# A change to a kernel

A Trainium2 kernel in Tile for eight cores. Each change is traced through the code before it is run; then its result is given, and at the end why.

## The inputs

From the reference program:

~~~python
D_MODEL = 1024
BATCH = 1
SEQ = 512
DEPTH = 2
GRID_W = 64
CTX_LEN = 256
N_BRANCH = 3
BRANCH_W = D_MODEL // 2
CONV_K = 31
DN_HEADS = 4
DN_HEAD_K = BRANCH_W // DN_HEADS
DN_HEAD_V = BRANCH_W // DN_HEADS
DN_CHUNK = 64
SHORT_K = 3
DA_HEADS = 4
DA_HEAD = BRANCH_W // (2 * DA_HEADS)
ROPE_BASE = 10000.0
Q_BLOCK = 128
RMS_EPS = 1e-6
LN_EPS = 1e-5
IN_WIDTHS = (BRANCH_W, BRANCH_W, BRANCH_W,
             BRANCH_W, BRANCH_W, BRANCH_W, BRANCH_W,
             2 * DN_HEADS, 2 * DN_HEADS,
             BRANCH_W, BRANCH_W, BRANCH_W, BRANCH_W,
             N_BRANCH * D_MODEL)
IN_SPLITS = tuple(sum(IN_WIDTHS[:i + 1]) for i in range(len(IN_WIDTHS) - 1))
N_IN = sum(IN_WIDTHS)
kernel_name = 'hybrid_conv_deltanet_diffattn_prefix_dit'
_drawn_inputs = setup_float32
def setup_float32(seed: int = 0) -> dict:
    key = jax.random.key(0)
    ks = jax.random.split(key, 24)
    f32 = jnp.float32
    nrm = lambda k, shape, s: jax.random.normal(k, shape, f32) * s
    dt = jnp.exp(jax.random.uniform(ks[11], (DEPTH, 2, DN_HEADS), f32, math.log(0.001), math.log(0.1)))
    return {
        'x': nrm(ks[0], (BATCH, SEQ, D_MODEL), 1.0),
        'c': nrm(ks[1], (BATCH, D_MODEL), 1.0),
        'ctx': nrm(ks[2], (BATCH, CTX_LEN, D_MODEL), 1.0),
        'c_ctx': nrm(ks[3], (D_MODEL,), 1.0),
        'w_ada': nrm(ks[4], (DEPTH, D_MODEL, 3 * D_MODEL), 0.5 * D_MODEL ** -0.5),
        'b_ada': nrm(ks[5], (DEPTH, 3 * D_MODEL), 0.01),
        'norm_g': 1.0 + nrm(ks[6], (DEPTH, D_MODEL), 0.02),
        'w_in': nrm(ks[7], (DEPTH, D_MODEL, N_IN), D_MODEL ** -0.5),
        'conv_w': nrm(ks[8], (DEPTH, CONV_K, BRANCH_W), CONV_K ** -0.5),
        'conv_b': nrm(ks[9], (DEPTH, BRANCH_W), 0.01),
        'conv_ln_g': 1.0 + nrm(ks[10], (DEPTH, BRANCH_W), 0.02),
        'conv_ln_b': nrm(ks[12], (DEPTH, BRANCH_W), 0.01),
        'dn_conv_w': nrm(ks[13], (DEPTH, SHORT_K, 3 * BRANCH_W), SHORT_K ** -0.5),
        'dn_a_log': jnp.log(jax.random.uniform(ks[14], (DEPTH, 2, DN_HEADS), f32, 1.0, 16.0)),
        'dn_dt_bias': dt + jnp.log(-jnp.expm1(-dt)),
        'dn_norm_g': 1.0 + nrm(ks[15], (DEPTH, DN_HEAD_V), 0.02),
        'da_q_norm_g': 1.0 + nrm(ks[16], (DEPTH, DA_HEAD), 0.02),
        'da_k_norm_g': 1.0 + nrm(ks[17], (DEPTH, DA_HEAD), 0.02),
        'da_lambda': nrm(ks[18], (DEPTH, 4, DA_HEAD), 0.1),
        'da_subln_g': 1.0 + nrm(ks[19], (DEPTH, 2 * DA_HEAD), 0.02),
        'w_branch': nrm(ks[20], (DEPTH, N_BRANCH, BRANCH_W, D_MODEL), BRANCH_W ** -0.5),
        'w_out': nrm(ks[21], (DEPTH, D_MODEL, D_MODEL), D_MODEL ** -0.5),
    }
def setup_float32(seed=0):
    import zlib
    import numpy as np
    out = dict(_drawn_inputs(seed))
    spreads = {}
    factors = {'b_ada': 5.97,
     'norm_g': 8.0,
     'conv_b': 8.0,
     'conv_ln_g': 8.0,
     'conv_ln_b': 8.0,
     'dn_norm_g': 8.0,
     'da_q_norm_g': 8.0,
     'da_k_norm_g': 8.0,
     'da_lambda': 4.456,
     'da_subln_g': 8.0}
    for name, (base, spread) in spreads.items():
        noise = np.random.default_rng([zlib.crc32(name.encode()), seed]).standard_normal(out[name].shape)
        drawn = base * np.exp(spread * noise) if base else spread * noise
        out[name] = jnp.asarray(drawn.astype(out[name].dtype))
    for name, factor in factors.items():
        out[name] = (out[name] * factor).astype(out[name].dtype)
    return out
def setup_inputs():
    return {k: jnp.asarray(v).astype(jnp.bfloat16) for k, v in setup_float32(0).items()}
~~~

## The kernel

This version passes the check below. Parts that the changes do not touch are left out, as marked.

~~~python
import math
import ml_dtypes
import numpy as np
import concourse.bass as bass
import concourse.tile as tile
from concourse import mybir
AF = mybir.ActivationFunctionType
ALU = mybir.AluOpType
F32 = mybir.dt.float32
BF = mybir.dt.bfloat16
H = mybir.dt.float16
I32 = mybir.dt.int32
LN2 = math.log(2.0)
P = 128
GROUP = [list(range(8))]
EPS = 1e-6
LN_EPS = 1e-5
BIG = -1.0e9
GS = ((0, 2, 256), (2, 4, 512))
PADOFF = (0, 258)
# ... lines 21 to 28 left out
def _host_consts():
# ... lines 30 to 49 left out
    for lv in range(7):
# ... lines 51 to 61 left out
    cb = np.concatenate([eye] + masks + [rt, eye64, ind2], axis=1).astype(bf)
# ... lines 63 to 69 left out
def kernel(tc, ins, outs):
# ... lines 71 to 74 left out
    cb_d = nc.inline_tensor(cb_np, name="cbst")
    cs_d = nc.inline_tensor(cs_np, name="rope")
    pid = nc.partition_id()
    sdir = pid % 2
    head = pid // 2
    import contextlib
    st = contextlib.ExitStack()
    with st:
        cp = st.enter_context(tc.sbuf_pool(name="const", bufs=1))
        wp = st.enter_context(tc.sbuf_pool(name="weights", bufs=1))
        ap = st.enter_context(tc.sbuf_pool(name="acts", bufs=1))
        sp = st.enter_context(tc.sbuf_pool(name="small", bufs=2))
        pp = st.enter_context(tc.psum_pool(name="ps", bufs=4))
        def psum(name):
            return pp.tile([P, 512], F32, name=name, tag="ps")
        def psumb(name):
            return pp.tile([P, 512], F32, name=name, tag="po", bufs=2)
        def psumc(name):
            return pp.tile([P, 512], F32, name=name, tag="pc", bufs=2)
        def psum_bf(name, dt=BF):
            return pp.tile([P, 1024], dt, name=name, tag="ps")
        V, A, G = nc.vector, nc.scalar, nc.gpsimd
        xin = ap.tile([96, 1024], BF, name="xin", tag="e1")
# ... lines 98 to 142 stand in the diff
        pr1 = cp.tile([22, P], BF, name="pr1")
        nc.sync.dma_start(
            out=pr1[0:18, :],
            in_=ins["dn_conv_w"].rearrange("l t (b x) -> (l t b) x", b=3)[:, bass.ds(head * 128, 128)],
        )
        alog = cp.tile([P, 2, 16], BF, name="alog")
# ... lines 149 to 151 left out
        pr2 = cp.tile([100, 64], BF, name="pr2")
        nc.sync.dma_start(out=pr2[0:62, :], in_=ins["conv_w"].rearrange("l k c -> (l k) c")[:, bass.ds(pid * 64, 64)])
        nc.sync.dma_start(out=pr2[62:64, :], in_=ins["da_q_norm_g"][:, :])
        nc.sync.dma_start(out=pr2[64:66, :], in_=ins["da_k_norm_g"][:, :])
        nc.sync.dma_start(out=pr2[66:68, :], in_=ins["conv_b"][:, bass.ds(pid * 64, 64)])
        nc.sync.dma_start(out=pr2[68:84, :], in_=ins["conv_ln_g"].rearrange("l (r p) -> (l r) p", p=64))
# ... lines 158 to 170 stand in the diff
            for n, nm in ((0, "wbc"), (2, "wba"), (1, "wbd")):
                t = wp.tile([P, 4, 1024], BF, name=f"{nm}{l}", tag=nm)
                dmas.append(nc.sync.dma_start(out=t[:], in_=ins["w_branch"][l, n].rearrange("(k p) n -> p k n", p=P)))
                d[nm] = t
            t = wp.tile([P, 8, 1024], BF, name=f"wo{l}", tag="wo")
# ... lines 176 to 189 stand in the diff
        identf = cp.tile([P, P], F32, name="identf")
        V.tensor_copy(identf[:], ident)
        onesf = cp.tile([P, P], F32, name="onesf")
        G.memset(onesf[:], 1.0)
        ones = cp.tile([P, P], BF, name="ones")
        G.memset(ones[:], 1.0)
# ... lines 196 to 199 left out
        def rsq(dst, src, scale, eps, name):
            p, w = src.shape[0], src.shape[1]
            xv = sp.tile([p, w], F32, name=f"rx{name}", bufs=1)
            iv = sp.tile([p, w], I32, name=f"ri{name}", bufs=1)
            V.tensor_scalar(xv[:], src, scale, eps, ALU.mult, ALU.add)
            V.tensor_scalar(iv[:], xv[:].bitcast(I32), 1, None, ALU.logical_shift_right)
            V.tensor_scalar(dst.bitcast(I32), iv[:], -1, 0x5F3759DF, ALU.mult, ALU.add)
            t = iv[:].bitcast(F32)
            for _ in range(2):
                V.tensor_tensor(t, dst, dst, ALU.mult)
                V.scalar_tensor_tensor(t, t, -0.5, xv[:], ALU.mult, ALU.mult)
                V.scalar_tensor_tensor(dst, t, 1.5, dst, ALU.add, ALU.mult)
# ... lines 212 to 261 left out
        xres = cp.tile([96, 1024], F32, name="xres")
        G.tensor_copy(xres[:], xin[:])
        ss = cp.tile([96, 4], F32, name="ss")
        for half in range(2):
            junk = sp.tile([96, 512], BF, name="junk", bufs=1)
            A.activation(junk[:], xin[:, half * 512 : half * 512 + 512], AF.Square, accum_out=ss[:, half : half + 1])
        def params():
            ps1 = psum_bf("ps_p1")
            nc.tensor.transpose(ps1[:, 0:22], pr1[:], ident[0:22, 0:22])
            nc.tensor.transpose(ps1[0:64, 32:132], pr2[:], ident[0:100, 0:100])
            V.tensor_copy(dnw[:].rearrange("p a -> p a"), ps1[:, 0:18])
            V.tensor_scalar(ogf[:, 0, :], ps1[:, 18:20], 0.5, None, ALU.mult)
            for l in range(2):
# ... lines 275 to 281 stand in the diff
                V.tensor_copy(cw[64 * ei : 64 * ei + 64, :, eo, p0 : p0 + n_], cwv[:, :, k0 : k0 + 2 * n_ - 1 : 2])
            for l in range(2):
                V.tensor_copy(dtb[:, l : l + 1], alog[:, 1, bass.ds(sdir * 4 + head + 8 * l, 1)])
                V.tensor_copy(nega[:, l : l + 1], alog[:, 0, bass.ds(sdir * 4 + head + 8 * l, 1)])
            A.activation(nega[:], nega[:], AF.Exp)
            V.tensor_scalar(nega[:], nega[:], -1.0, None, ALU.mult)
            lamp = ap.tile([P, 4, 64], F32, name="lamp", tag="rb")
            lams = cp.tile([P, 4], F32, name="lams")
            lt = lamt[:].rearrange("p l (a b) c -> p (l a) b c", b=2)
            V.tensor_tensor(lamp[:], lt[:, :, 0, :], lt[:, :, 1, :], ALU.mult)
            V.tensor_reduce(lams[:], lamp[:], mybir.AxisListType.X, ALU.add)
            A.activation(lams[:], lams[:], AF.Exp)
            for l in range(2):
                V.tensor_tensor(neglam[:, l : l + 1], lams[:, 2 * l + 1 : 2 * l + 2], lams[:, 2 * l : 2 * l + 1], ALU.subtract)
                V.tensor_scalar(neglam[:, l : l + 1], neglam[:, l : l + 1], -lam_init[l], None, ALU.add)
        lam_init = [0.8 - 0.6 * math.exp(-0.3 * l) for l in range(2)]
# ... lines 298 to 304 stand in the diff
        dtb = cp.tile([P, 2], F32, name="dtb")
        nega = cp.tile([P, 2], F32, name="nega")
        neglam = cp.tile([P, 2], F32, name="neglam")
        ident16 = cp.tile([P, P], H, name="ident16")
        rotf = cp.tile([P, P], F32, name="rotf")
        trif = cp.tile([P, P], F32, name="trif")
        def build_diag(l):
            dgs = cp.tile([P, 9, P], BF, name=f"dgs{l}", tag="dgs")
            dgc = cp.tile([P, 16, 128], BF, name=f"dgc{l}", tag="dgc")
# ... lines 314 to 327 left out
        pads = []
        for nm in ("k", "q", "v"):
# ... lines 330 to 332 left out
        CW0, CW1 = 15, 15 + 256 + 30
        cpad = cp.tile([P, 256 + 512 + 64], H, name="cpad")
        G.memset(cpad[:], 0.0)
        Wb = W
        for l in range(2):
            last = l == 1
            Wl = Wb[l]
            xg = [1] if last else [0, 1]
            tk = 64 if last else 96
            t0 = 32 if last else 0
            def tv(g):
                return slice(64, 96) if g == 0 else slice(0, 64)
            ada, hA = ADA[l]
            V.tensor_tensor(ss[:, 2:3], ss[:, 0:1], ss[:, 1:2], ALU.add)
            rx = sp.tile([96, 1], F32, name="rx")
            rsq(rx[:], ss[:, 2:3], 1.0 / 1024, EPS, "x")
# ... lines 349 to 351 left out
            with tc.collective(replica_groups=GROUP, shared_outs=[t[:] for tt in hT for t in tt], sems=4) as cc:
# ... lines 353 to 359 stand in the diff
                        nc.tensor.transpose(ps_h[:, kk * 96 : kk * 96 + 96], xn[:, kk * 128 : kk * 128 + 128], identf[0:96, 0:96])
                    phv = ps_h[:, 0:384].rearrange("p (k t) -> p k t", k=4)
                    for g in (1, 0):
                        v = 1 - g
                        hm = sp.tile([P, 4, TN[g]], F32, name=f"hm{g}", bufs=1)
# ... lines 365 to 373 left out
            if l == 0:
                V.tensor_copy(ident16[:], ident)
                V.tensor_copy(rotf[:], rotm)
                V.tensor_copy(trif[:], tri)
# ... lines 378 to 386 stand in the diff
                    first_mm = nc.tensor.matmul(
                        ps[0 : m1 - m0, 0:n], w[:, k, m0:m1], hmov(g, k), start=k == 0, stop=k == 7
                    )
                    mm_log.append(first_mm)
                return ps
# ... lines 392 to 435 stand in the diff
            sqq = ap.tile([P, 768], BF, name="sqq", tag="sqq")
            qlo = 256 if last else 0
            V.tensor_tensor(sqq[:, qlo:768], qT[:, qlo:768], qT[:, qlo:768], ALU.mult)
            for c in range(6):
                nc.tensor.matmul(
                    ps_s[:, 16 + 2 * c : 18 + 2 * c], bd[64:66, c * 128 : (c + 1) * 128], identf[64:66, 64:66], start=True, stop=True
# ... lines 442 to 474 left out
            gr = sp.tile([P, 3, 6], F32, name="gr")
# ... lines 476 to 488 left out
            V.scalar_tensor_tensor(colb[:], lr[:, 0:6], -0.5, cum[:, 0, :], ALU.mult, ALU.subtract)
            ex = sp.tile([P, 4, 6], F32, name="ex")
            V.tensor_tensor(ex[:, 0, :], gr[:, 2, :], cum[:, 0, :], ALU.add)
            V.tensor_tensor(ex[:, 1, :], colb[:], cum[:, 1, :], ALU.add)
            V.tensor_scalar(ex[:, 2, :], spl[:, 0, :], -1.0, -math.log(2.0), ALU.mult, ALU.add)
# ... lines 494 to 501 stand in the diff
            VK = ap.tile([P, 6, 256], H, name="VK", tag="xr")
            Kd = ap.tile([P, 6, P], H, name="Kd")
            def rows(g, r, name, mask=None):
                c0, nch, n = GS[g]
                ps = psum(name)
# ... lines 507 to 516 left out
            for g in (0, 1):
# ... lines 518 to 552 left out
                ps_kt = psum_bf("ps_kt", H)
                ps_vt = psum_bf("ps_vt", H)
                for ci in range(nch):
                    cs_ = slice((c0 + ci) * 128, (c0 + ci + 1) * 128)
                    nc.tensor.transpose(ps_kt[:, ci * 128 : (ci + 1) * 128], kT[:, cs_], ident16[:])
                    nc.tensor.transpose(ps_vt[:, ci * 128 : (ci + 1) * 128], vT[:, cs_], ident16[:])
                def scale(o, ps, r):
                    V.tensor_tensor(
                        o,
                        ps[:, 0:n].rearrange("p (c i) -> p c i", c=nch),
# ... lines 563 to 606 stand in the diff
            Qg = ap.tile([P, 6, P], H, name="Qg", tag="sqq")
            def pos(c):
                return sdir * (1 - 2 * c) + c if c < 2 else sdir * (7 - 2 * c) + c
            for c2 in range(3):
# ... lines 611 to 619 stand in the diff
                ps_b = psum("ps_b")
                for ci in range(nch):
                    c = c0 + ci
                    nc.tensor.matmul(ps_mm[:, ci * 128 : (ci + 1) * 128], UW[:, c, 128:256], Kd[:, c], start=True, stop=True)
                    nc.tensor.matmul(ps_b[:, ci * 128 : (ci + 1) * 128], Kd[:, c], UW[:, c, 0:128], start=True, stop=True)
# ... lines 625 to 633 left out
            for g in xg:
                c0, nch, n = GS[g]
                ps_q = psum("ps_q")
                for ci in range(nch):
                    c = c0 + ci
                    nc.tensor.matmul(ps_q[:, ci * 128 : (ci + 1) * 128], UW[:, c, 128:256], PT[:, c], start=True, stop=True)
                V.tensor_tensor(
                    Qg[:, c0 : c0 + nch].rearrange("p c i -> p (c i)"), qe[:, c0 * 128 : c0 * 128 + n], ps_q[:, 0:n], ALU.subtract
# ... lines 642 to 659 stand in the diff
                c0, nch, n = GS[g]
                ps_o = psum("ps_o")
                for ci in range(nch):
                    c = c0 + ci
                    o = ps_o[:, ci * 128 : (ci + 1) * 128]
# ... lines 665 to 706 stand in the diff
            av = ap.tile([P, 6, P], H, name="av")
            ps_as = psumb("ps_as")
            sqa = ap.tile([P, 768], BF, name="sqa")
            qkraw = ap.tile([P, 768], F32, name="qkraw")
# ... lines 711 to 717 stand in the diff
                    nc.tensor.matmul(ps_as[:, 2 * c : 2 * c + 2], sqa[:, c * 128 : (c + 1) * 128], ind2, start=True, stop=True)
            ra = sp.tile([P, 12], F32, name="ra")
            rsq(ra[:], ps_as[:, 0:12], 1.0 / 64, EPS, "a")
            rah = sp.tile([P, 12], BF, name="rah")
# ... lines 722 to 755 left out
                        nc.tensor.matmul(ps_v[:, ci * 128 : (ci + 1) * 128], lh, Wl["av"][:, k, :], start=k == 0, stop=k == 7)
                A.copy(av[:, c0 : c0 + nch], ps_v[:, 0:n].rearrange("p (c i) -> p c i", c=nch))
            oas = ap.tile([P, 8, tk], H, name=f"oas{l}", tag="dqT")
            oar = ap.tile([P, 8, tk], H, name=f"oar{l}", tag="oar")
            for g in xg:
# ... lines 761 to 770 left out
                nm = sp.tile([P, 4], BF, name="nm")
# ... lines 772 to 788 left out
                for kt in range(nk):
                    nc.tensor.matmul(ps_av[:, 0:n], av[:, kt], pT[:, kt, :], start=kt == 0, stop=kt == nk - 1)
                ps_su = psumb("ps_su")
                for ci in range(nch):
                    for kt in range(nk):
# ... lines 794 to 810 stand in the diff
                    oas[:, :, tv(g)],
# ... lines 812 to 817 stand in the diff
                        inc = cc.remote_dma_broadcast_einops(o[:], s_[:], remote_sem=cc.sems[i], rearrange=pat)
                        cc.wait_inc(cc.sems[i], inc, acquire=[o[:]])
            m = ap.tile([P, 8, tk], F32, name=f"m{l}", tag="qkraw")
            mb = ap.tile([P, 8, tk], H, name=f"mb{l}", tag="mb")
            grv = gr[:].rearrange("p r j t -> p (r j) t")
            def branch(n, y, w, alloc, first, final):
                for half in range(2):
                    ps = alloc("ps_br")
# ... lines 826 to 838 left out
                    if not first:
                        V.tensor_tensor(mb[:, half * 4 : half * 4 + 4] if final else mh, mh, pm[:], ALU.add)
            def headnorm(o, zog, name, alloc):
                sq = ap.tile([P, 4, tk], BF, name=f"sqh{name}{l}", tag="sqh")
                V.tensor_tensor(sq[:], o[:], o[:], ALU.mult)
                ps = alloc("ps_hn")
# ... lines 845 to 856 stand in the diff
                return y
            a2a(
                (
                    (czr, czs, "R p S a t -> S p R a t"),
                    (zr, zs, "R p S t -> S p R t"),
# ... lines 862 to 882 left out
            cy = ap.tile([64, 8, tk], F32, name=f"cy{l}", tag="bd")
# ... lines 884 to 889 left out
            yc = ap.tile([P, 4, tk], H, name=f"yc{l}", tag="yc")
            for e in range(2):
                V.scalar_tensor_tensor(
                    yc[64 * e : 64 * e + 64], cy[:].rearrange("p (h s) t -> p h s t", s=2)[:, :, e, :], 0.25,
# ... lines 894 to 907 stand in the diff
            oa = ap.tile([P, 4, tk], F32, name=f"oa{l}", tag="dA")
# ... lines 909 to 940 left out
~~~

## The check

Each version is built for the chip and then run in the instruction-level simulator with its race detector on. The run must end, and the outputs must be finite and agree with the reference within bounds. A version can fail by a data race, a semaphore race, a deadlock, NaN or inf, wrong values, a read of memory that it has not written, or a refusal by the build. The simulator fills memory that was never written with NaN and refuses most reads of bytes that still belong to an earlier tile. Tile gives a tile its slot at its first write; tiles of one tag take their slots in the order in which the code first writes them, while other ready work may be reordered; a deadlock over slots is found when the kernel is built. The race detector takes semaphore waits and drains, with what follows from them, as order. Queue order serves between TensorE's matmuls and transposes, except in the row-tile case below; on another engine it does not order a compute instruction's write after an earlier compute instruction's read, whatever the distance. It also counts as data races, when nothing orders them, two engines on one PSUM bank and 32-partition quadrant, reads included; two matmuls from different row tiles of one tiling mode into one bank and quadrant; and two Pool instructions in which different Q7 cores both read or both write the same 16 partitions, the cores being counted from each operand's start partition. A wait on an engine's compute instruction covers its earlier compute instructions. Most reads of SBUF or PSUM bytes last written under another tensor's name are refused, padding included.

## Change 1, to the kernel above

~~~diff
--- before.py
+++ after.py
@@ -98,45 +98,54 @@
         vr = cp.tile([38, P], BF, name="vr")
         cb = cp.tile([P, cb_np.shape[1]], BF, name="cb")
         wada0 = ap.tile([P, 8, 384], BF, name="wada0", tag="pT1")
+        nc.scalar.dma_start(out=cb[:, 0:128], in_=cb_d[:, 0:128])
         nc.sync.dma_start(out=vr[0:8, :], in_=ins["c"][0].rearrange("(k p) -> k p", p=P))
-        nc.scalar.dma_start(out=cb[:, 0:128], in_=cb_d[:, 0:128])
-        nc.sync.dma_start(out=vr[8:16, :], in_=ins["c_ctx"].rearrange("(k p) -> k p", p=P))
+        nc.scalar.dma_start(out=vr[8:16, :], in_=ins["c_ctx"].rearrange("(k p) -> k p", p=P))
+        nc.sync.dma_start(out=vr[16:32, :], in_=ins["norm_g"].rearrange("l (k p) -> (l k) p", p=P))
+        nc.scalar.dma_start(out=vr[32:38, :], in_=ins["b_ada"].rearrange("l (j p) -> (l j) p", p=P))
+        nc.sync.dma_start(out=wada0[:], in_=ins["w_ada"][0].rearrange("(k p) n -> p k n", p=P))
         nc.scalar.dma_start(out=xin[0:64, :], in_=ins["x"][0])
-        nc.sync.dma_start(out=xin[64:96, :], in_=ins["ctx"][0])
-        nc.scalar.dma_start(out=vr[16:32, :], in_=ins["norm_g"].rearrange("l (k p) -> (l k) p", p=P))
-        nc.sync.dma_start(out=wada0[:], in_=ins["w_ada"][0].rearrange("(k p) n -> p k n", p=P))
-        nc.scalar.dma_start(out=vr[32:38, :], in_=ins["b_ada"].rearrange("l (j p) -> (l j) p", p=P))
+        nc.scalar.dma_start(out=xin[64:96, :], in_=ins["ctx"][0])
         ident = cb[:, 0:128]
         negmask = [cb[:, 128 * (1 + l) : 128 * (2 + l)] for l in range(7)]
         rotm = cb[:, 1024:1152]
         eye64 = cb[:, 1152:1216]
         ind2 = cb[:, 1216:1218]
-        W = []
         w_in = ins["w_in"]
-        def load_win(l):
-            d = {}
-            def sl(name, ncols, parts):
+        def gated(dmas, after):
+            for i in dmas:
+                tc.add_manual_dep(
+                    i.ins, after.ins.name,
+                    mybir.DependencyInfo(mybir.DependencyClass.Sync, mybir.DependencyReason.DATA), reason="load later",
+                )
+        def load_win(l, names, d):
+            parts = {
+                "dk": [(head * 128 + 2048, 128)],
+                "cz": [(pid * 64 + 1024, 64), (sdir * 4 + head + 3584, 1), (sdir * 4 + head + 3592, 1)],
+                "dq": [(head * 128 + 1536, 128)],
+                "dv": [(head * 128 + 2560, 128)],
+                "qk": [(pid * 64 + 3600, 64), (pid * 64 + 4112, 64)],
+                "av": [(head * 128 + 4624, 128)],
+                "vg": [(pid * 64, 64), (pid * 64 + 512, 64)],
+                "z": [(head * 128 + sdir * 2064 + 3072, 128)],
+                "ga": [(pid * 384 + 5648, 384)],
+            }
+            dmas = []
+            for name in names:
+                ncols = sum(n for _, n in parts[name])
                 t = wp.tile([P, 8, ncols], BF, name=f"w{name}{l}", tag=f"w{name}")
                 o = 0
-                for off, n in parts:
-                    nc.sync.dma_start(
+                for off, n in parts[name]:
+                    dmas.append(nc.sync.dma_start(
                         out=t[:, :, o : o + n],
                         in_=w_in[l, :, bass.ds(off, n)].rearrange("(k p) n -> p k n", p=P),
                         allow_slow_non_contiguous=n < 4,
-                    )
+                    ))
                     o += n
                 d[name] = t
-            sl("dk", 128, [(head * 128 + 2048, 128)])
-            sl("cz", 66, [(pid * 64 + 1024, 64), (sdir * 4 + head + 3584, 1), (sdir * 4 + head + 3592, 1)])
-            sl("dq", 128, [(head * 128 + 1536, 128)])
-            sl("dv", 128, [(head * 128 + 2560, 128)])
-            sl("qk", 128, [(pid * 64 + 3600, 64), (pid * 64 + 4112, 64)])
-            sl("av", 128, [(head * 128 + 4624, 128)])
-            sl("vg", 128, [(pid * 64, 64), (pid * 64 + 512, 64)])
-            sl("z", 128, [(head * 128 + sdir * 2064 + 3072, 128)])
-            sl("ga", 384, [(pid * 384 + 5648, 384)])
-            return d
-        W.append(load_win(0))
+            return dmas
+        W = [{}, {}]
+        load_win(0, ["dk"], W[0])
         dirc = cp.tile([P, 384], BF, name="dircs")
         nc.sync.dma_start(out=dirc[:], in_=dirc_d[bass.ds(sdir * 128, 128), :])
         tri, capP, capA = dirc[:, 0:128], dirc[:, 128:256], dirc[:, 256:384]
@@ -158,13 +167,18 @@
         nc.sync.dma_start(out=pr2[84:100, :], in_=ins["conv_ln_b"].rearrange("l (r p) -> (l r) p", p=64))
         nc.sync.dma_start(out=pr1[18:20, :], in_=ins["dn_norm_g"][:, :])
         nc.sync.dma_start(out=pr1[20:22, :], in_=ins["da_subln_g"][:, :])
+        load_win(0, ["dq"], W[0])
         rope = cp.tile([P, 1024], F32, name="ropec")
-        nc.sync.dma_start(out=rope[:], in_=cs_d[:, :])
         lamt = ap.tile([P, 2, 4, 64], BF, name="lamt", tag="sqk")
-        nc.sync.dma_start(out=lamt[:], in_=ins["da_lambda"][:, :, :].flatten().partition_broadcast(P).rearrange("p (l a c) -> p l a c", l=2, a=4))
         wada1 = [ap.tile([P, 4, 384], BF, name=f"wada1{i}", tag=("UW", "czr")[i]) for i in range(2)]
-        for i in range(2):
-            nc.sync.dma_start(out=wada1[i][:], in_=ins["w_ada"][1, 512 * i : 512 * i + 512].rearrange("(k p) n -> p k n", p=P))
+        def load_rest():
+            ds_ = [nc.sync.dma_start(out=lamt[:], in_=ins["da_lambda"][:, :, :].flatten().partition_broadcast(P).rearrange("p (l a c) -> p l a c", l=2, a=4))]
+            ds_ += load_win(0, ["cz", "dv", "qk"], W[0])
+            ds_.append(nc.sync.dma_start(out=rope[:], in_=cs_d[:, :]))
+            ds_ += load_win(0, ["av", "vg", "z", "ga"], W[0])
+            for i in range(2):
+                ds_.append(nc.sync.dma_start(out=wada1[i][:], in_=ins["w_ada"][1, 512 * i : 512 * i + 512].rearrange("(k p) n -> p k n", p=P)))
+            return ds_
         def load_merge(l, after=None):
             d = {}
             dmas = []
@@ -176,14 +190,8 @@
             dmas.append(nc.sync.dma_start(out=t[:], in_=ins["w_out"][l].rearrange("(k p) n -> p k n", p=P)))
             d["wo"] = t
             if after is not None:
-                for i in dmas:
-                    tc.add_manual_dep(
-                        i.ins, after.ins.name,
-                        mybir.DependencyInfo(mybir.DependencyClass.Sync, mybir.DependencyReason.DATA), reason="load later",
-                    )
+                gated(dmas, after)
             return d
-        W[0].update(load_merge(0))
-        W.append(load_win(1))
         warm = cp.tile([1, 1], F32, name="warm")
         V.memset(warm[:], 0.0)
         A.activation(warm[:], warm[:], AF.Exp)
@@ -275,7 +283,8 @@
                 V.tensor_scalar(ogf[:, 1, l : l + 1], ps1[:, 20 + l : 21 + l], 0.5 * (1.0 - lam_init[l]), None, ALU.mult)
             V.tensor_scalar(qkgf[0:64, :], ps1[0:64, 94:96], 0.125, None, ALU.mult)
             V.tensor_copy(qkgf[64:128, :], ps1[0:64, 96:98])
-            V.tensor_copy(cvbf[:], ps1[0:64, 98:100])
+            V.tensor_copy(cvbf[0:64, :], ps1[0:64, 98:100])
+            V.tensor_copy(cvbf[64:128, :], ps1[0:64, 98:100])
             V.tensor_copy(lng[:].rearrange("p a l r -> p (a l r)"), ps1[0:64, 100:132])
             cwv = ps1[0:64, 32:94].rearrange("p (l k) -> p l k", l=2)
             for ei, eo, k0, n_, p0 in ((0, 0, 0, 16, 0), (1, 0, 1, 15, 0), (0, 1, 1, 15, 1), (1, 1, 0, 16, 0)):
@@ -298,7 +307,7 @@
         dnw = cp.tile([P, 18], BF, name="dnw")
         ogf = cp.tile([P, 2, 2], F32, name="ogf")
         qkgf = cp.tile([P, 2], F32, name="qkgf")
-        cvbf = cp.tile([64, 2], F32, name="cvbf")
+        cvbf = cp.tile([P, 2], F32, name="cvbf")
         lng = cp.tile([64, 2, 2, 8], BF, name="lng")
         cw = cp.tile([P, 2, 2, 16], BF, name="cw")
         G.memset(cw[:], 0.0)
@@ -353,7 +362,10 @@
                 for i in range(2):
                     xsl = slice(512 * i, 512 * i + 512)
                     xn = ap.tile([96, 512], F32, name=f"xn{i}", tag=("t1", "t2")[i])
-                    V.tensor_scalar(xn[:], (xin if l == 0 else xres)[:, xsl], rx[:], None, ALU.mult)
+                    if i == 0:
+                        V.tensor_scalar(xn[:], (xin if l == 0 else xres)[:, xsl], rx[:], None, ALU.mult)
+                    else:
+                        A.activation(xn[:], (xin if l == 0 else xres)[:, xsl], AF.Copy, scale=rx[:])
                     ps_h = psum("ps_h")
                     for kk in range(4):
                         k = 4 * i + kk
@@ -378,9 +390,15 @@
                 params()
             dgs, dgc = build_diag(l)
             mm_log = []
+            gate_mm = [None]
             def hmov(g, k):
                 return hT[k // 4][g][:, k % 4].rearrange("p r t -> p (r t)")
             def proj(w, m0, m1, g, name, alloc=psum):
+                if gate_mm[0] is not None:
+                    with tc.issue_after(gate_mm[0].ins):
+                        return proj_(w, m0, m1, g, name, alloc)
+                return proj_(w, m0, m1, g, name, alloc)
+            def proj_(w, m0, m1, g, name, alloc):
                 ps = alloc(name)
                 n = GS[g][2]
                 for k in range(8):
@@ -392,44 +410,68 @@
             qkvT = {}
             cz_ps = {}
             bd = ap.tile([P, 768], F32, name="bd")
-            def dproj(nm, idx, groups):
-                o = ap.tile([P, 768], H, name=f"d{nm}T")
-                for g in groups:
-                    c0, nch, n = GS[g]
-                    ps = proj(Wl["d" + nm], 0, 128, g, f"ps_d{nm}")
-                    pad = pads[idx]
-                    A.copy(pad[:, PADOFF[g] + 1 : PADOFF[g] + 1 + n], ps[:, 0:n])
-                    ps2 = psum(f"ps_c{nm}")
-                    for t in range(3):
-                        nc.tensor.matmul(
-                            ps2[:, 0:n], dgs[:, {"q": 0, "k": 1, "v": 2}[nm] + 3 * t, :],
-                            pad[:, PADOFF[g] + t : PADOFF[g] + t + n], start=t == 0, stop=t == 2,
+            units = []
+            for nm, idx, groups in (("k", 0, (1, 0)), ("q", 1, (1,) if last else (1, 0)), ("cz", 3, (1, 0)), ("v", 2, (1, 0))):
+                units += [(nm, idx, g) for g in groups]
+            def dproj(nm, idx, g):
+                if nm == "cz":
+                    return proj(Wl["cz"], 0, 66, g, "ps_cz")
+                return proj(Wl["d" + nm], 0, 128, g, f"ps_d{nm}")
+            def dconv(nm, idx, g, ps):
+                c0, nch, n = GS[g]
+                if nm == "cz":
+                    A.copy(bd[64:66, c0 * 128 : c0 * 128 + n], ps[64:66, 0:n])
+                    if g in xg:
+                        th = sp.tile([P, 512], H, name="th")
+                        A.activation(th[0:64, 0:n], ps[0:64, 0:n], AF.Tanh, scale=0.5)
+                        V.scalar_tensor_tensor(
+                            czs[:, :, 1, tv(g)],
+                            th[0:64, 0:n].rearrange("p (r t) -> p r t", r=8), 1.0,
+                            ps[0:64, 0:n].rearrange("p (r t) -> p r t", r=8), ALU.add, ALU.mult,
                         )
-                    th = sp.tile([P, 512], H, name="th")
-                    A.activation(th[:, 0:n], ps2[:, 0:n], AF.Tanh, scale=0.5)
-                    V.scalar_tensor_tensor(o[:, c0 * 128 : c0 * 128 + n], th[:, 0:n], 1.0, ps2[:, 0:n], ALU.add, ALU.mult)
-                qkvT[nm] = o
-            dproj("k", 0, [0, 1])
-            dproj("q", 1, xg)
+                    return
+                if nm not in qkvT:
+                    qkvT[nm] = ap.tile([P, 768], H, name=f"d{nm}T")
+                o = qkvT[nm]
+                pad = pads[idx]
+                (A.copy if nm != "q" else V.tensor_copy)(pad[:, PADOFF[g] + 1 : PADOFF[g] + 1 + n], ps[:, 0:n])
+                ps2 = psum(f"ps_c{nm}")
+                for t in range(3):
+                    nc.tensor.matmul(
+                        ps2[:, 0:n], dgs[:, {"q": 0, "k": 1, "v": 2}[nm] + 3 * t, :],
+                        pad[:, PADOFF[g] + t : PADOFF[g] + t + n], start=t == 0, stop=t == 2,
+                    )
+                th = sp.tile([P, 512], H, name="th")
+                A.activation(th[:, 0:n], ps2[:, 0:n], AF.Tanh, scale=0.5)
+                V.scalar_tensor_tensor(o[:, c0 * 128 : c0 * 128 + n], th[:, 0:n], 1.0, ps2[:, 0:n], ALU.add, ALU.mult)
             czs = ap.tile([64, 8, 2, tk], H, name=f"czs{l}", tag="czs")
             czr = ap.tile([64, 8, 2, tk], H, name=f"czr{l}", tag="czr")
-            for g in (0, 1):
-                c0, nch, n = GS[g]
-                ps = proj(Wl["cz"], 0, 66, g, "ps_cz")
-                A.copy(bd[64:66, c0 * 128 : c0 * 128 + n], ps[64:66, 0:n])
-                if g in xg:
-                    th = sp.tile([P, 512], H, name="th")
-                    A.activation(th[0:64, 0:n], ps[0:64, 0:n], AF.Tanh, scale=0.5)
-                    V.scalar_tensor_tensor(
-                        czs[:, :, 1, tv(g)],
-                        th[0:64, 0:n].rearrange("p (r t) -> p r t", r=8), 1.0,
-                        ps[0:64, 0:n].rearrange("p (r t) -> p r t", r=8), ALU.add, ALU.mult,
-                    )
+            pend = []
+            for u in units:
+                if u[0] == "v" and u[2] == 1:
+                    break
+                pend.append((u, dproj(*u)))
+                if l == 0 and u[0] == "k" and u[2] == 1:
+                    gated(load_rest(), mm_log[7])
+                    W[0].update(load_merge(0, after=mm_log[7]))
+                if len(pend) > 2:
+                    u_, ps_ = pend.pop(0)
+                    dconv(*u_, ps_)
+            pv = [dproj("v", 2, 1)]
+            for u_, ps_ in pend:
+                dconv(*u_, ps_)
+            pv.append(dproj("v", 2, 0))
+            for g in (1, 0):
+                dconv("v", 2, g, pv[1 - g])
+            vT = qkvT["v"]
+            gate_mm[0] = mm_log[-1]
+            if l == 0:
+                load_win(1, ["dk", "dq", "cz", "dv", "qk", "av", "vg", "z", "ga"], W[1])
             kT, qT = qkvT["k"], qkvT["q"]
             if l == 0:
                 ADA.append(adaln(1, lambda k, j: wada1[k // 4][:, k % 4, j * 128 : (j + 1) * 128]))
             else:
-                Wl.update(load_merge(1, after=mm_log[-1]))
+                Wl.update(load_merge(1, after=mm_log[7]))
             ps_s = psum("ps_s")
             sqk = ap.tile([P, 768], BF, name="sqk", tag="sqk")
             V.tensor_tensor(sqk[:], kT[:], kT[:], ALU.mult)
@@ -494,8 +536,6 @@
             V.tensor_copy(ex[:, 3, :], cum[:, 1, :])
             exs = sp.tile([P, 4, 6], F32, name="exs")
             A.activation(exs[:], ex[:], AF.Exp)
-            dproj("v", 2, [0, 1])
-            vT = qkvT["v"]
             UT = ap.tile([P, 6, P], H, name="UT")
             PT = ap.tile([P, 6, P], H, name="PT")
             qe = ap.tile([P, 768], H, name="qe", tag="qe")
@@ -563,44 +603,44 @@
                         exs[:, r, c0 : c0 + nch].unsqueeze(2).to_broadcast([P, nch, P]),
                         ALU.mult,
                     )
-                scale(VK[:, c0 : c0 + nch, 0:128], ps_vt, 2)
                 scale(VK[:, c0 : c0 + nch, 128:256], ps_kt, 0)
-                scale(Kd[:, c0 : c0 + nch], ps_kt, 1)
-            Tc = [None, None]
-            Nc = [None, None]
+                for ci in range(nch):
+                    c = c0 + ci
+                    A.activation(VK[:, c, 0:128], ps_vt[:, ci * 128 : (ci + 1) * 128], AF.Copy, scale=exs[:, 2, c : c + 1])
+                    A.activation(Kd[:, c], ps_kt[:, ci * 128 : (ci + 1) * 128], AF.Copy, scale=exs[:, 1, c : c + 1])
+            NT = [None] * 3
             for lv in range(7):
-                for g in (0, 1):
-                    c0, nch, n = GS[g]
-                    mk = negmask[lv].unsqueeze(1).to_broadcast([P, nch, P])
+                for g in (1, 2, 0):
+                    mk = negmask[lv].unsqueeze(1).to_broadcast([P, 2, P])
                     ps_z = psum("ps_z")
-                    for ci in range(nch):
+                    for ci in range(2):
                         nc.tensor.matmul(
-                            ps_z[:, ci * 128 : (ci + 1) * 128], UT[:, c0 + ci], ident16[:] if lv == 0 else Tc[g][:, ci],
+                            ps_z[:, ci * 128 : (ci + 1) * 128], UT[:, 2 * g + ci], ident16[:] if lv == 0 else NT[g][:, 1, ci],
                             start=True, stop=True,
                         )
-                    pz = ps_z[:, 0:n].rearrange("p (c i) -> p c i", c=nch)
+                    pz = ps_z[:, 0:256].rearrange("p (c i) -> p c i", c=2)
                     if lv == 0:
-                        newT = sp.tile([P, nch, P], H, name=f"T{g}")
-                        V.tensor_tensor(newT[:], pz, mk, ALU.mult)
-                        newN = sp.tile([P, nch, P], H, name=f"N{g}")
-                        V.tensor_tensor(newN[:], UT[:, c0 : c0 + nch], mk, ALU.mult)
-                        Tc[g], Nc[g] = newT, newN
+                        new = sp.tile([P, 2, 2, P], H, name=f"NT{g}")
+                        V.tensor_tensor(new[:, 1], pz, mk, ALU.mult)
+                        V.tensor_tensor(new[:, 0], UT[:, 2 * g : 2 * g + 2], mk, ALU.mult)
+                        NT[g] = new
                         continue
-                    Z = ap.tile([P, nch, P], H, name=f"Z{g}")
+                    Z = sp.tile([P, 2, P], H, name=f"Z{g}", bufs=1)
                     V.tensor_tensor(Z[:], pz, mk, ALU.mult)
                     ps_n = psum("ps_n")
-                    for ci in range(nch):
-                        nc.tensor.matmul(ps_n[:, ci * 128 : (ci + 1) * 128], Z[:, ci], Nc[g][:, ci], start=True, stop=True)
-                    newN = sp.tile([P, nch, P], H, name=f"N{g}")
-                    A.copy(newN[:], ps_n[:, 0:n].rearrange("p (c i) -> p c i", c=nch))
-                    if lv < 6:
-                        ps_t = psum("ps_t")
-                        for ci in range(nch):
-                            nc.tensor.matmul(ps_t[:, ci * 128 : (ci + 1) * 128], Nc[g][:, ci], Z[:, ci], start=True, stop=True)
-                        newT = sp.tile([P, nch, P], H, name=f"T{g}")
-                        (A.copy if g == 1 else V.tensor_copy)(newT[:], ps_t[:, 0:n].rearrange("p (c i) -> p c i", c=nch))
-                        Tc[g] = newT
-                    Nc[g] = newN
+                    nt = 2 if lv < 6 else 1
+                    for ci in range(2):
+                        nc.tensor.matmul(ps_n[:, ci * 128 : (ci + 1) * 128], Z[:, ci], NT[g][:, 0, ci], start=True, stop=True)
+                    if nt == 2:
+                        for ci in range(2):
+                            nc.tensor.matmul(
+                                ps_n[:, 256 + ci * 128 : 256 + (ci + 1) * 128], NT[g][:, 0, ci], Z[:, ci], start=True, stop=True
+                            )
+                    new = sp.tile([P, 2, 2, P], H, name=f"NT{g}")
+                    (V.tensor_copy if (g == 0 and lv % 2) else A.copy)(
+                        new[:, 0:nt].rearrange("p a c i -> p (a c i)"), ps_n[:, 0 : 256 * nt]
+                    )
+                    NT[g] = new
             UW = ap.tile([P, 6, 256], H, name="UW", tag="UW")
             Mpos = ap.tile([P, 6, P], H, name="Mpos", tag="dkT")
             Bpos = ap.tile([P, 6, P], F32, name="Bpos", tag="e1")
@@ -611,9 +651,9 @@
                 ps_u = psum("ps_u")
                 for e in range(2):
                     c = 2 * c2 + e
-                    N_ = Nc[0][:, c] if c < 2 else Nc[1][:, c - 2]
+                    N_ = NT[c2][:, 0, e]
                     nc.tensor.matmul(ps_u[:, e * 256 : (e + 1) * 256], N_, VK[:, c], start=True, stop=True)
-                (A.copy if c2 % 2 else V.tensor_copy)(UW[:, 2 * c2 : 2 * c2 + 2], ps_u[:].rearrange("p (c i) -> p c i", c=2))
+                (A.copy if c2 != 1 else V.tensor_copy)(UW[:, 2 * c2 : 2 * c2 + 2], ps_u[:].rearrange("p (c i) -> p c i", c=2))
             for g in (0, 1):
                 c0, nch, n = GS[g]
                 ps_mm = psum("ps_mm")
@@ -642,18 +682,16 @@
                 )
             Spos = ap.tile([P, 6, P], H, name="Spos", tag="sqk")
             Snat = ap.tile([P, 6, P], H, name="Snat", tag="dvT")
-            V.memset(Snat[:], 0.0)
+            G.memset(Snat[:], 0.0)
             def chunkof(p):
                 return pos(p)
             V.tensor_copy(Spos[:, 1], Bpos[:, 0])
-            V.tensor_copy(Snat[:, bass.ds(chunkof(1), 1), :].rearrange("p a i -> p (a i)"), Bpos[:, 0])
+            A.copy(Snat[:, bass.ds(chunkof(1), 1), :].rearrange("p a i -> p (a i)"), Bpos[:, 0])
             for p_ in range(1, 5):
                 ps_st = psum("ps_st")
                 nc.tensor.matmul(ps_st[:, 0:128], Mpos[:, p_], Spos[:, p_], start=True, stop=True)
                 V.tensor_tensor(Spos[:, p_ + 1], ps_st[:, 0:128], Bpos[:, p_], ALU.add)
-                V.tensor_tensor(
-                    Snat[:, bass.ds(chunkof(p_ + 1), 1), :].rearrange("p a i -> p (a i)"), ps_st[:, 0:128], Bpos[:, p_], ALU.add
-                )
+                A.copy(Snat[:, bass.ds(chunkof(p_ + 1), 1), :].rearrange("p a i -> p (a i)"), Spos[:, p_ + 1])
             ods = ap.tile([P, 8, tk], H, name=f"ods{l}", tag="qe")
             odr = ap.tile([P, 8, tk], H, name=f"odr{l}", tag="odr")
             for g in xg:
@@ -665,42 +703,6 @@
                     nc.tensor.matmul(o, UW[:, c, 0:128], PT[:, c], start=True, stop=False)
                     nc.tensor.matmul(o, Snat[:, c], Qg[:, c], start=False, stop=True)
                 A.copy(ods[:, :, tv(g)], ps_o[:, 0:n].rearrange("p (r t) -> p r t", r=8))
-            for g in xg:
-                c0, nch, n = GS[g]
-                ps = proj(Wl["vg"], 0, 128, g, "ps_vg", psumc)
-                th = sp.tile([P, 512], H, name="thc")
-                A.activation(th[0:64, 0:n], ps[64:128, 0:n], AF.Tanh, scale=0.5)
-                off = CW0 if g == 0 else CW1
-                V.scalar_tensor_tensor(cpad[0:64, off : off + n], th[0:64, 0:n], 1.0, ps[0:64, 0:n], ALU.add, ALU.mult)
-                V.tensor_copy(cpad[64:128, off - 1 : off - 1 + n], cpad[0:64, off : off + n])
-                ps_cv = psumc("ps_cv")
-                for t in range(16):
-                    s0 = off - 15 + 2 * t
-                    nc.tensor.matmul(ps_cv[:, 0 : n // 2], dgc[:, t, :], cpad[:, s0 : s0 + n : 2], start=t == 0, stop=t == 15)
-                for e in range(2):
-                    V.tensor_scalar(
-                        czs[:, :, 0, tv(g)][:, :, e::2], ps_cv[64 * e : 64 * e + 64, 0 : n // 2].rearrange("p (r t) -> p r t", r=8),
-                        cvbf[:, l : l + 1], None, ALU.add,
-                    )
-            zs = ap.tile([P, 8, tk], H, name=f"zs{l}", tag="zs")
-            zr = ap.tile([P, 8, tk], H, name=f"zr{l}", tag="zr")
-            gs = ap.tile([P, 8, 3, tk], H, name=f"gs{l}", tag="gs")
-            gr = ap.tile([P, 8, 3, tk], H, name=f"gr{l}", tag="gr")
-            for g in xg:
-                c0, nch, n = GS[g]
-                ps = proj(Wl["z"], 0, 128, g, "ps_z_", psumc)
-                th = sp.tile([P, 512], H, name="thc")
-                A.activation(th[:, 0:n], ps[:, 0:n], AF.Tanh, scale=0.5)
-                V.scalar_tensor_tensor(
-                    zs[:, :, tv(g)],
-                    th[:, 0:n].rearrange("p (r t) -> p r t", r=8), 1.0,
-                    ps[:, 0:n].rearrange("p (r t) -> p r t", r=8), ALU.add, ALU.mult,
-                )
-                for j in range(3):
-                    ps = proj(Wl["ga"], 128 * j, 128 * j + 128, g, "ps_ga", psumc)
-                    A.activation(
-                        gs[:, :, j, tv(g)], ps[:, 0:n].rearrange("p (r t) -> p r t", r=8), AF.Tanh, scale=0.5
-                    )
             aq = ap.tile([65, 768], H, name="aq")
             ak = ap.tile([65, 768], H, name="ak")
             G.memset(ak[64:65, :], 64.0)
@@ -711,7 +713,7 @@
             for g in (0, 1):
                 c0, nch, n = GS[g]
                 ps = proj(Wl["qk"], 0, 128, g, "ps_qk", psumb)
-                V.tensor_copy(qkraw[:, c0 * 128 : c0 * 128 + n], ps[:, 0:n])
+                A.copy(qkraw[:, c0 * 128 : c0 * 128 + n], ps[:, 0:n])
                 A.activation(sqa[:, c0 * 128 : c0 * 128 + n], ps[:, 0:n], AF.Square)
                 for ci in range(nch):
                     c = c0 + ci
@@ -794,17 +796,13 @@
                         nc.tensor.matmul(
                             ps_su[:, ci : ci + 1], pT[:, kt, ci * 128 : (ci + 1) * 128], ones[:, 0:1], start=kt == 0, stop=kt == nk - 1
                         )
-                rs = sp.tile([P, 4], F32, name="rs")
-                V.reciprocal(rs[:, 0:nch], ps_su[:, 0:nch])
-                rsh = sp.tile([P, 4], BF, name="rsh")
-                V.tensor_copy(rsh[:, 0:nch], rs[:, 0:nch])
-                rsl = sp.tile([P, 4], BF, name="rsl")
-                V.tensor_tensor(rsl[:, 0:nch], rs[:, 0:nch], rsh[:, 0:nch], ALU.subtract)
+                rs = sp.tile([P, 4], H, name="rs")
+                with nc.allow_low_precision("normalizer rounded like its product"):
+                    V.reciprocal(rs[:, 0:nch], ps_su[:, 0:nch])
                 ps_rb = psumb("ps_rb")
                 for ci in range(nch):
                     o = ps_rb[:, ci * 128 : (ci + 1) * 128]
-                    nc.tensor.matmul(o, rsh[:, ci : ci + 1].to_broadcast([P, P]), ident, start=True, stop=False)
-                    nc.tensor.matmul(o, rsl[:, ci : ci + 1].to_broadcast([P, P]), ident, start=False, stop=True)
+                    nc.tensor.matmul(o, rs[:, ci : ci + 1].to_broadcast([P, P]), ident16[:], start=True, stop=True)
                 rb = ap.tile([P, 512], F32, name="rb", tag="rb")
                 A.copy(rb[:, 0:n], ps_rb[:, 0:n])
                 V.tensor_tensor(
@@ -812,6 +810,42 @@
                     ps_av[:, 0:n].rearrange("p (r t) -> p r t", r=8),
                     rb[:, 0:n].rearrange("p (r t) -> p r t", r=8), ALU.mult,
                 )
+            for g in xg:
+                c0, nch, n = GS[g]
+                ps = proj(Wl["vg"], 0, 128, g, "ps_vg", psumc)
+                th = sp.tile([P, 512], H, name="thc")
+                A.activation(th[0:64, 0:n], ps[64:128, 0:n], AF.Tanh, scale=0.5)
+                off = CW0 if g == 0 else CW1
+                V.scalar_tensor_tensor(cpad[0:64, off : off + n], th[0:64, 0:n], 1.0, ps[0:64, 0:n], ALU.add, ALU.mult)
+                G.tensor_copy(cpad[64:128, off - 1 : off - 1 + n], cpad[0:64, off : off + n])
+                ps_cv = psumc("ps_cv")
+                for t in range(16):
+                    s0 = off - 15 + 2 * t
+                    nc.tensor.matmul(ps_cv[:, 0 : n // 2], dgc[:, t, :], cpad[:, s0 : s0 + n : 2], start=t == 0, stop=t == 15)
+                for e in range(2):
+                    A.activation(
+                        czs[:, :, 0, tv(g)][:, :, e::2], ps_cv[64 * e : 64 * e + 64, 0 : n // 2].rearrange("p (r t) -> p r t", r=8),
+                        AF.Identity, bias=cvbf[64 * e : 64 * e + 64, l : l + 1],
+                    )
+            zs = ap.tile([P, 8, tk], H, name=f"zs{l}", tag="zs")
+            zr = ap.tile([P, 8, tk], H, name=f"zr{l}", tag="zr")
+            gs = ap.tile([P, 8, 3, tk], H, name=f"gs{l}", tag="gs")
+            gr = ap.tile([P, 8, 3, tk], H, name=f"gr{l}", tag="gr")
+            for g in xg:
+                c0, nch, n = GS[g]
+                ps = proj(Wl["z"], 0, 128, g, "ps_z_", psumc)
+                th = sp.tile([P, 512], H, name="thc")
+                A.activation(th[:, 0:n], ps[:, 0:n], AF.Tanh, scale=0.5)
+                V.scalar_tensor_tensor(
+                    zs[:, :, tv(g)],
+                    th[:, 0:n].rearrange("p (r t) -> p r t", r=8), 1.0,
+                    ps[:, 0:n].rearrange("p (r t) -> p r t", r=8), ALU.add, ALU.mult,
+                )
+                for j in range(3):
+                    ps = proj(Wl["ga"], 128 * j, 128 * j + 128, g, "ps_ga", psumc)
+                    A.activation(
+                        gs[:, :, j, tv(g)], ps[:, 0:n].rearrange("p (r t) -> p r t", r=8), AF.Tanh, scale=0.5
+                    )
             def a2a(pairs):
                 with tc.collective(replica_groups=GROUP, shared_outs=[o[:] for o, _, _ in pairs], sems=len(pairs)) as cc:
                     for i, (o, s_, pat) in enumerate(pairs):
@@ -845,12 +879,14 @@
                 for h in range(4):
                     nc.tensor.matmul(ps[0:tk, h : h + 1], sq[:, h, :], ones_h[:, 0:1], start=True, stop=True)
                 V.tensor_tensor(o[:], o[:], zog[:], ALU.mult)
-                r_ = sp.tile([tk, 4], F32, name=f"rh{tk}")
-                rsq(r_[:], ps[0:tk, 0:4], 1.0, EPS, f"h{tk}")
+                rf = sp.tile([tk, 4], F32, name=f"rf{tk}")
+                rsq(rf[:], ps[0:tk, 0:4], 1.0, EPS, f"h{tk}")
+                r_ = sp.tile([tk, 4], H, name=f"rh{tk}")
+                V.tensor_copy(r_[:], rf[:])
                 ps2 = alloc("ps_hr")
                 for h in range(4):
                     nc.tensor.matmul(
-                        ps2[:, h * tk : (h + 1) * tk], r_[:, h : h + 1].to_broadcast([tk, P]), identf[0:tk, 0:tk], start=True, stop=True
+                        ps2[:, h * tk : (h + 1) * tk], r_[:, h : h + 1].to_broadcast([tk, P]), ident16[0:tk, 0:tk], start=True, stop=True
                     )
                 y = ap.tile([P, 4, tk], H, name=f"{name}{l}", tag=name)
                 V.tensor_tensor(y[:], o[:], ps2[:, 0 : 4 * tk].rearrange("p (h t) -> p h t", h=4), ALU.mult)
@@ -894,14 +930,14 @@
                     czr[:].rearrange("p (h s) a t -> p h s a t", s=2)[:, :, e, 1, :], ALU.mult, ALU.mult,
                 )
             branch(0, yc, "wbc", psumc, True, False)
-            gl = ap.tile([P, 8, 96], F32, name=f"gl{l}", tag="bd")
+            gl = ap.tile([P, 8, 96], H, name=f"gl{l}", tag="bd")
             G.tensor_scalar(gl[:, :, 0:64], ada[:, 0, 16:24].unsqueeze(2).to_broadcast([P, 8, 64]), 0.5, None, ALU.mult)
             G.tensor_scalar(gl[:, :, 64:96], ada[:, 1, 16:24].unsqueeze(2).to_broadcast([P, 8, 32]), 0.5, None, ALU.mult)
             gatT = ap.tile([96, 1024], F32, name=f"gatT{l}", tag="gatT")
             for half in range(2):
                 ps = psumc("ps_gt")
                 for d4 in range(4):
-                    nc.tensor.matmul(ps[0:96, d4 * 128 : d4 * 128 + 128], gl[:, half * 4 + d4, :], identf[:], start=True, stop=True)
+                    nc.tensor.matmul(ps[0:96, d4 * 128 : d4 * 128 + 128], gl[:, half * 4 + d4, :], ident16[:], start=True, stop=True)
                 A.copy(gatT[:, half * 512 : half * 512 + 512], ps[0:96, :])
             a2a(((oar, oas, "R p S t -> S p R t"),))
             oav = oar[:].rearrange("p (h s) t -> p h s t", s=2)
~~~

### Trace

1. Diff in order.
 - Opening loads: `cb`, `vr`, `xin` and `wada0` change DMA queue and order, same slices.
 - `load_win` takes a list of names; `gated` adds Sync edges; only `dk` is loaded at once.
 - `dq` follows. `rope`, `lamt`, `cz`, `dv`, `qk`, `av`, `vg`, `z`, `ga` and `wada1` move into `load_rest()`.
 - Layer 0 merge and layer 1 weights lose their early load.
 - `cvbf` grows to [P, 2] and is filled twice.
 - `xn1` is made by ScalarE.
 - `proj` is wrapped in `issue_after`; projections become a `units` pipeline with `pend` and `pv` over tag `ps` (4 slots).
 - `dproj("v")` moves up.
 - `VK`/`Kd` scaling goes partly to ScalarE; the level loop becomes three pairs with `NT`, one bank each.
 - `UW` copies, `Snat` memset and copies change engine.
 - vg/z/ga move after attention; the cpad shift goes to Pool, the conv bias to ScalarE.
 - `rs`, `r_` and `gl` become fp16.

2. Opening loads. `vr` rows 0:8, 8:16, 16:32 and 32:38 cover 38 rows. `xin` rows 0:64 and 64:96 cover 96. `cb[:, 0:128]` is still loaded. Every byte keeps a writer.

3. `cvbf`: rows 0:64 and 64:128 both come from `ps1[0:64, 98:100]`. The later bias slices `cvbf[64 * e : 64 * e + 64, l : l + 1]` for e = 0 and 1 are both filled. Output `czs` has 64 partitions, and the PSUM input starts at 0 or 64. ScalarE may read PSUM; this closes.

4. The `units` pipeline, slots of tag `ps`. Layer 0 order is k1, k0, q1, q0, cz1, cz0, then break at v1. After q1, `pend` holds three banks, and `dconv` of k1 takes the fourth for `ps_ck`. q0 then asks for a bank, which k1's released bank gives, since `A.copy(pad...)` has read it. After the loop `pend` holds cz1 and cz0; v1 is the third bank. The cz handlers take none; v0 follows, then each v conv. Layer 1 omits q0 only. Four slots suffice with no cycle.

5. `gate_mm`: it is None during these projections and set to `mm_log[-1]` after v0. Later projections get edges to an earlier matmul, so no cycle arises. `load_win(1, ...)` is traced before layer 0 reads `qk` and others from one-buffer tags, and its writes wait on releases after those readers. The readers do not need the layer 1 tiles, so the wait is one way.

6. Moved loads. The question for each is who reads it before `load_rest()` is traced. The call is `if l == 0 and u[0] == "k" and u[2] == 1:` followed by `gated(load_rest(), mm_log[7])`. It stands after the first projection has appended eight matmuls, so index 7 exists. That point is inside the unit loop.

7. `cz`, `dv`: first read by `dproj` of cz1 and v1, traced after k1. Written in time. `qk`, `av`, `vg`, `z`, `ga` are read later still. `wada1` is read by `adaln(1, ...)` after the loop. These close.

8. `lamt`: its only printed reader is in `params()`: `lt = lamt[:].rearrange("p l (a b) c -> p (l a) b c", b=2)`, then `V.tensor_tensor(lamp[:], lt[:, :, 0, :], lt[:, :, 1, :], ALU.mult)`. `params()` is a plain Python function, so its instructions are traced at the call. The call is the context line just above `dgs, dgc = build_diag(l)`, and that precedes `mm_log = []`, the `units` list and the loop. So at l = 0 the trace order is: `params()` reads `lamt`; `build_diag`; eight k matmuls; the DMA into `lamt`.

9. Could anything else write `lamt` first? Before the change, the DMA stood directly beneath the `tile` call, ahead of the loop. The diff removes that line and places its only copy as the first element of `ds_` in `load_rest()`. The tile is declared with `tag="sqk"`, and the name is not rebound in the printed lines. The tags `sqk` tiles (`sqk`, `Spos`) are different tiles and are written later. A dependency tracked from access history can only make the late DMA a write after read; it cannot make the earlier read wait for it. No slot has been given to `lamt` when it is read, or at best the bytes are never written.

10. Consequence: `lamp`, `lams`, `neglam` all rest on that read. It happens on every schedule, since the read precedes the write in the program and the DMA is additionally gated behind `mm_log[7]`. `rope` has the same shape of move; its first reader is in lines left out, so it adds nothing certain.

11. Level loop. Pair g covers chunks 2g and 2g+1. At lv 0, `new[:, 1]` is T and `new[:, 0]` is N. At lv 3, N occupies columns 0:256 and T 256:512 of one bank, 512 fp32 in all. At lv 6, nt = 1 copies 256 columns, and `NT[c2][:, 0, e]` reads the N half. Complete groups with start and stop both true do not disturb earlier data, since the Trainium skill's PSUM page says `first_mm` clears bits, not data. This closes.

12. Remaining engines. `G.memset(Snat)` and `G.tensor_copy(cpad...)` touch SBUF only, as Pool must. The cpad shift follows the VectorE write, which itself follows the cpad memset, so the Pool pair is ordered through VectorE. fp16 `rs`, `r_` and `gl` meet `ident16` of the same dtype, and the reciprocal has its permission block.

13. Weighing: slots, PSUM and the new operands close. The `lamt` read ahead of its only write is certain and early, in layer 0's parameter preparation. The forecast is a refused read of memory never written; NaN carried through `neglam` or a build refusal over the missing write would be other faces of the same fault.

Verdict before the run: it reads memory that it has not written, or goes out of bounds (chance of passing: 4 in 100).

### Result

The version read memory that it had not written, or went out of bounds.

~~~text
concourse.bass_interp.WorkerFailure: Worker process crashed during simulation: 1 (exit code 1), 2 (exit code 1), 3 (exit code 1), 4 (exit code 1), 5 (exit code 1), 6 (exit code 1), 7 (exit code 1), 8 (exit code 1)
Worker 1 raised RuntimeError: Attempt to read data for sbuf tensor lamt_150 (id: 17) accessed memory that's uninitialized
(The other workers' errors are in this exception's `raised`, and on stderr.)
~~~

## Trying a fix

Steps 8 and 9 found this fault: the message's `lamt_150` is the tile `lamt`, read in `params()` ahead of its only DMA. The repair here traces that DMA before the `params()` call; placing it directly beneath the `tile` call leaves the other loads gated in `load_rest()`.

~~~diff
--- before.py
+++ after.py
@@ -171,8 +171,8 @@
         rope = cp.tile([P, 1024], F32, name="ropec")
         lamt = ap.tile([P, 2, 4, 64], BF, name="lamt", tag="sqk")
+        nc.sync.dma_start(out=lamt[:], in_=ins["da_lambda"][:, :, :].flatten().partition_broadcast(P).rearrange("p (l a c) -> p l a c", l=2, a=4))
         wada1 = [ap.tile([P, 4, 384], BF, name=f"wada1{i}", tag=("UW", "czr")[i]) for i in range(2)]
         def load_rest():
-            ds_ = [nc.sync.dma_start(out=lamt[:], in_=ins["da_lambda"][:, :, :].flatten().partition_broadcast(P).rearrange("p (l a c) -> p l a c", l=2, a=4))]
-            ds_ += load_win(0, ["cz", "dv", "qk"], W[0])
+            ds_ = load_win(0, ["cz", "dv", "qk"], W[0])
             ds_.append(nc.sync.dma_start(out=rope[:], in_=cs_d[:, :]))
             ds_ += load_win(0, ["av", "vg", "z", "ga"], W[0])
~~~

The DMA now precedes `params()` in the trace, so the multiply into `lamp` waits for it. `lamt` takes the `sqk` slot before the later tiles of that tag, as in the passing kernel, and no space is added. The failing version had already been built, so a slot deadlock is unlikely. What the stop may have hidden is a late first load of `rope`, whose reader is left out, a race, or fp16 range in `rs`; these leave moderate risk. Chance of passing: 82 in 100.

The patched version passed the check.

The pass confirms that the `lamt` read was the fault that stopped the run and that no further fault stops the check; the patched version was not run on a chip. The patch cures the fault. It gives up the gate on one load: the `lamt` DMA no longer waits for `mm_log[7]`. All other loads in `load_rest()` stay late, `rope` among them, and no other place needed mending.

## Why change 1 failed

Dependencies follow the order in which the code is traced, so a write traced after a read can only wait for that read. A function's instructions are traced where it is called. Before the change, the DMA stood among the opening loads, ahead of the call of `params()`, and that order alone protected the multiply in `params()`.

A chip would be harmed (not run): by the code's order, the multiply would take whatever bytes lay in that SBUF space, and `neglam` would be computed from them.

The trace in hindsight. The forecast was right, by the real cause. Step 8 decided it by setting the call of `params()` ahead of the loop that calls `load_rest()`; step 9 added that history makes the DMA only a write after read. The result settles step 9's either-or ("or at best the bytes are never written") for uninitialized bytes, and step 13's hedge between a refused read, NaN and a build refusal for the first. Step 10 rightly counted nothing certain against `rope`, its reader being left out; the patched version keeps its late load and passes.

To carry over. When a load is moved into a function called later, find where each reader's function is called, not where it is defined, and compare that with the load's new call; if a reader comes first, trace that load ahead of it and leave the others late.
